# A change to a kernel

A Trainium2 kernel in raw Bass. Each change is traced through the code before it is run; then its result is given, and at the end why.

## The inputs

From the reference program:

~~~python
D_MODEL = 1024
BATCH = 1
SEQ = 1024
DEPTH = 1
LRU_WIDTH = 5 * D_MODEL // 4
LRU_BLOCKS = 16
LRU_BLOCK = LRU_WIDTH // LRU_BLOCKS
CONV_WIDTH = 4
LRU_C = 8.0
RW_HEAD = 64
RW_WIDTH = D_MODEL
RW_HEADS = RW_WIDTH // RW_HEAD
RW_DECAY_LORA = 64
RW_AAA_LORA = 64
RW_MV_LORA = 32
RW_GATE_LORA = 160
RW_LN_EPS = 64e-5
ATT_HEAD = 64
ATT_HEADS = D_MODEL // ATT_HEAD
ATT_KV_HEADS = ATT_HEADS // 4
ATT_GROUP = ATT_HEADS // ATT_KV_HEADS
ATT_WIDTH = ATT_HEADS * ATT_HEAD
KV_WIDTH = ATT_KV_HEADS * ATT_HEAD
WINDOW = 128
BLOCK = 128
D_FF = -(-8 * D_MODEL // (3 * 256)) * 256
N_BRANCH = 3
RMS_EPS = 1e-6
QK_EPS = 1e-6
NEG_INF = -1e30
RW_SIZES = (RW_WIDTH, RW_WIDTH, RW_WIDTH, RW_DECAY_LORA, RW_AAA_LORA, RW_GATE_LORA)
RW_COLS = sum(RW_SIZES)
RW_POINTS = tuple(int(v) for v in np.cumsum(RW_SIZES)[:-1])
IN_SIZES = (LRU_WIDTH, LRU_WIDTH, RW_COLS, ATT_WIDTH, KV_WIDTH, KV_WIDTH, N_BRANCH * D_MODEL)
IN_COLS = sum(IN_SIZES)
~~~

The reference program's inputs, by name, type and shape:

~~~text
x: float32 [1, 1024, 1024]
c: float32 [1, 1024]
w_ada: float32 [1, 1024, 6144]
b_ada: float32 [1, 6144]
w_in: float32 [1, 1024, 10528]
conv_w: float32 [1, 4, 1280]
conv_b: float32 [1, 1280]
lru_wa: float32 [1, 16, 80, 80]
lru_ba: float32 [1, 1280]
lru_wx: float32 [1, 16, 80, 80]
lru_bx: float32 [1, 1280]
lru_lambda: float32 [1, 1280]
w_lru_o: float32 [1, 1280, 1024]
rw_mu: float32 [1, 3360]
rw_w0: float32 [1, 1024]
rw_w2: float32 [1, 64, 1024]
rw_a0: float32 [1, 1024]
rw_a2: float32 [1, 64, 1024]
rw_g2: float32 [1, 160, 1024]
rw_kk: float32 [1, 1024]
rw_ka: float32 [1, 1024]
rw_rk: float32 [1, 1024]
rw_ln_w: float32 [1, 1024]
rw_ln_b: float32 [1, 1024]
rw_v0: float32 [0, 1024]
rw_v1: float32 [0, 1024, 32]
rw_v2: float32 [0, 32, 1024]
w_rw_o: float32 [1, 1024, 1024]
q_gain: float32 [1, 64]
k_gain: float32 [1, 64]
sinks: float32 [1, 16]
w_att_o: float32 [1, 1024, 1024]
w_out: float32 [1, 1024, 1024]
w_ffn_in: float32 [1, 1024, 5632]
w_ffn_out: float32 [1, 2816, 1024]
~~~

## The kernel

This version passes the check below. Parts that the changes do not touch are left out, as marked.

~~~python
import math
from contextlib import ExitStack
import numpy as np
import concourse.bass as bass
from concourse import mybir
F32 = mybir.dt.float32
F32R = mybir.dt.float32r
I32 = mybir.dt.int32
ALU = mybir.AluOpType
ACT = mybir.ActivationFunctionType
AX = mybir.AxisListType
P = 128
T = 1024
D = 1024
KT = D // P
# ... lines 16 to 23 left out
CHUNK = 64
# ... lines 25 to 40 left out
MOD_SH1, MOD_SC1, MOD_G1, MOD_SH2, MOD_SC2, MOD_G2, MOD_N = range(0, 56, 8)
# ... lines 42 to 54 left out
def constants():
# ... lines 56 to 69 left out
    for lv in range(LEVELS):
        s = 2 ** lv
        at = C_LV + 2 * lv * CHUNK
# ... lines 73 to 87 left out
class Block:
    def __init__(self, name, c, i=0):
        at = BASE[name] + c
        self.slot = at % 2
        self.before = i * PER[name] + at
        self.loads = i * (PER[name] // 2) + at // 2 - STREAM_START // 2
def build(nc, a, out):
    ctx = ExitStack()
    with ctx:
# ... lines 97 to 103 left out
        x_hi = sb("x_hi", [P, KT, T], F32R)
        x_lo = sb("x_lo", [P, KT, T], F32R)
        w_raw = sb("w_raw", [P, 2, 1024])
        w_hi = sb("w_hi", [P, 2, 1024], F32R)
        w_lo = sb("w_lo", [P, 2, 1024], F32R)
# ... lines 109 to 113 left out
        mod = sb("mod", [P, 56])
        small = sb("small", [P, 96])
        ARENA = 25472
        arena = sb("arena", [P, ARENA])
        ps = ctx.enter_context(nc.psum_tensor("ps", [P, 8, 512], F32))
        ident = keep[:, C_ID:C_ID + P]
        headsum = keep[:, C_BD:C_BD + P]
        ones = keep[:, C_ONE:C_ONE + P]
        def carve(sizes):
            at, got = 0, {}
# ... lines 124 to 128 left out
        def pair_of(slot):
            return ps[:, 2 * slot:2 * slot + 2, :]
        def halves(ap):
            return ap.rearrange("p (h n) -> p h n", h=2)
# ... lines 133 to 136 left out
        s_wsplit = sem("weights_split")
        s_dense = sem("dense_done")
        s_yb, s_gst, s_ya = (sem(n) for n in ("y_b_stored", "gate_stored", "y_a_stored"))
        s_yc = [sem(f"y_c_stored_{t}") for t in range(2)]
        stream_sems = [s_dense, s_whi, s_wsplit]
        engine_sems = {"pe": [s_dense], "act": [s_yb, s_gst, s_ya, *s_yc], "dve": [], "pool": [s_whi, s_wsplit]}
        def made_by(engine, *names):
            got = [sem(n) for n in names]
            engine_sems[engine] += got
            return got if len(got) > 1 else got[0]
# ... lines 147 to 157 left out
        h_pe, h_tmp, h_hi, h_lo = made_by("pe", "xnT_done"), made_by("dve", "h_ready"), made_by("act", "h_high"), made_by("dve", "h_low")
# ... lines 159 to 162 left out
        def upto(n):
            return max(n, 0) + 1 if isinstance(n, int) else n + 1
# ... lines 165 to 167 left out
        def load_block(sp, blk, src, width):
            n = src.shape[1] * width
            dst = w_raw[:, blk.slot, 0:n].rearrange("p (k m) -> p k m", m=width)
            sp.wait_ge(s_wsplit, upto(blk.before - 1))
            wait_alone(sp)
            sp.dma_start(dst, src).then_inc(s_w[blk.slot], 16)
        def split_block(pool, blk, n):
            raw, hi, lo = (t[:, blk.slot, 0:n] for t in (w_raw, w_hi, w_lo))
            pool.wait_ge(s_w[blk.slot], blk.loads * 16 + 16)
            pool.wait_ge(s_dense, upto(blk.before - 1))
            wait_alone(pool)
            nc.gpsimd.tensor_copy(hi, raw).then_inc(s_whi, 1)
            pool.wait_ge(s_whi, upto(blk.before + 1))
            nc.gpsimd.tensor_tensor(lo, raw, hi.bitcast(F32), ALU.subtract).then_inc(s_wsplit, 1)
        def three_passes(dst, w, x, first, last):
            (wh, wl), (xh, xl) = w, x
            n = len(dst)
            for m, (wp, xp) in enumerate(((wh, xh), (wh, xl), (wl, xh))):
# ... lines 186 to 192 stand in the diff
                if ready is not None:
# ... lines 194 to 203 stand in the diff
            return w[:, bass.ds(c0, n)].rearrange("(k p) m -> p k m", p=P)
        st0 = carve([("row_rw", P), ("row_lru", P), ("row_mod", P), ("xs", 8 * D), ("tmp", 2 * T), ("acc", 2 * 1024),
                     ("ada", ADA_SLOTS * 1024)])
        ada_w0 = st0["ada"].rearrange("p (s m) -> p s m", s=ADA_SLOTS)
        ada_acc0 = st0["acc"].rearrange("p (s m) -> p s m", s=2)
        row_rw, row_lru, row_mod = st0["row_rw"], st0["row_lru"], st0["row_mod"]
        xs = st0["xs"].rearrange("p (t d) -> p t d", t=8)
        h_tmpb = st0["tmp"].rearrange("p (s n) -> p s n", s=2)
        sq0 = st0["tmp"].rearrange("p (s n) -> p s n", s=2)
        sumsq, rstd = small[:, 0:8], small[:, 8:16]
        sinks_b = small[:, 16:32]
        gains = small[:, 32:34]
        rate, rate2 = small[:, 34:34 + LRU_T], small[:, 50:50 + LRU_T]
# ... lines 217 to 231 left out
        def load_gains(sp):
            for col, name in ((0, "q_gain"), (1, "k_gain")):
                for h in range(2):
                    sp.dma_start(gains[64 * h:64 * h + 64, col:col + 1], a[name].rearrange("a (n o) -> n (a o)", o=1)).then_inc(gain_sem, 16)
# ... lines 236 to 248 left out
        AM_BA, AM_BR, AM_KA, AM_KR = range(4)
# ... lines 250 to 257 left out
        def bank(B, n, rows=slice(0, P)):
# ... lines 259 to 291 left out
        ADA_PHASE = 4
# ... lines 293 to 318 left out
        squares = at_["sq"].rearrange("p (s n) -> p s n", s=2)
# ... lines 320 to 322 left out
        t_half, t_ns, t_vt, t_kt, t_sc, t_pt, t_o = made_by(
            "pe", "projection_half_done", "norm_sums_done", "kv_transposed", "k_transposed_back", "scores_done", "probs_transposed", "attention_out_done")
        t_cp, t_sq, t_rt, t_v, t_e, t_ptc, t_oc, t_k2 = made_by(
            "act", "projection_copied", "head_squares", "head_root", "kv_ready", "exp_done", "probs_t_ready", "attention_out_ready", "k_ready")
        t_rc, t_n, t_d, t_p, t_z, t_dc = made_by("dve", "head_rsqrt", "k_normed", "softmax_steps", "probs_ready", "att_zeroed", "denominator_steps")
        mg = carve([("x2", KT * T), ("mix", KT * T), ("gt", 2 * T), ("t", 2 * T), ("pad", 1536), ("yraw", 2 * T), ("more", T)])
        assert 20 * T + 1536 >= 12296 + 6 * T + 3 * 9 * P and LRU_ARENA <= ARENA
        x2 = mg["x2"].rearrange("p (k n) -> p k n", k=KT)
        mix = mg["mix"].rearrange("p (k n) -> p k n", k=KT)
        yraw = [mg["yraw"][:, 0:T], mg["yraw"][:, T:2 * T], mg["more"]]
        Y_SLOTS = len(yraw)
        x_in = mg["pad"][:, 0:T]
        gtl = mg["gt"].rearrange("p (s n) -> p s n", s=2)
        mt = mg["t"].rearrange("p (s n) -> p s n", s=2)
        x2_acc, x2_diag = gtl[:, 0, :], gtl[:, 1, :].rearrange("p (b n) -> p b n", b=8)
        s_y = [sem(f"y_tile_loaded_{k}") for k in range(Y_SLOTS)]
        s_g = [sem("gate_tile_loaded_0"), sem("gate_tile_loaded_1")]
        s_x2, s_out = sem("x_loaded_again"), sem("out_stored")
# ... lines 341 to 347 stand in the diff
        HALF = KT // 2
        NY = sum(kts for _, kts, *_ in BR)
        Y0 = [sum(kts for _, kts, *_ in BR[:g]) for g in range(len(BR))]
        M_EV = {nm: 1 if gi is None else 2 for nm, _, _, _, _, gi in BR}
        FIRST_GATED = 2
        FIRST_WITH_X, X_BLOCKS = 3, (1, 5)
        Y_TICKS = {ALL - UNITS - 3: (0, 1), ALL - UNITS - 2: (2, 3)}
        EARLY = UNITS // 2
# ... lines 356 to 364 left out
        lam_s = made_by("dve", "lambda_steps")
# ... lines 366 to 369 left out
        PREP = ("L", "mid", "df", "ff", "Lc", "before", "kk", "gain", "k", "b", "rk", "al", "rt", "bt", "kt")
# ... lines 371 to 389 left out
        def _(sp):
# ... lines 391 to 396 left out
            for part, (n0, n1) in enumerate(ADA_PARTS):
                for n in range(n0, n1):
# ... lines 399 to 401 left out
                    sp.dma_start(ada_w0[:, n % ADA_SLOTS, :], src).then_inc(s_ada[part], 16)
# ... lines 403 to 423 left out
            with sp.Fori(0, TURNS["lru"]) as g:
                for c, (kind, j) in enumerate(LRU_ORDER):
# ... lines 426 to 435 left out
                    if c in (4, 6, 8, 9):
                        first = ADA_PHASE * (4, 6, 8, 9).index(c)
# ... lines 438 to 442 left out
            for gg in range(GROUPS):
                b = Block("att", 3 * gg)
                dst = w_raw[:, b.slot, :].rearrange("p (k s m) -> p k s m", k=KT, s=2)
                sp.wait_ge(s_wsplit, upto(b.before - 1))
                for s in range(2):
                    src = cols(w_in, COL_K + 256 * s + HEAD * gg, HEAD)
                    sp.dma_start(dst[:, :, s, :], src).then_inc(s_w[b.slot] if s else s_kfirst, 16)
# ... lines 450 to 455 left out
            def load_y(g, part):
                if g < len(BR):
                    _, kts, _, row0, y, _ = BR[g]
                    for k in range(kts)[part]:
                        n = Y0[g] + k
                        sp.wait_ge(m_lo, upto(n - Y_SLOTS + 1))
                        sp.dma_start(yraw[n % Y_SLOTS], y[row0 + k * P:row0 + (k + 1) * P, :]).then_inc(s_y[n % Y_SLOTS], 16)
            def load_x(t):
                if t == 0:
                    sp.wait_ge(t_oc, upto(ALL))
                else:
                    sp.wait_ge(m_pe, upto(t))
                sp.dma_start(x_in, a["x"][0, t * P:(t + 1) * P, :]).then_inc(s_x2, 16)
            load_y(0, slice(0, 4))
            for g, (nm, kts, wname, row0, _, _) in enumerate(BR):
# ... lines 471 to 474 left out
                for part, (i0, i1) in enumerate(((0, 2), (2, 4))):
                    if g > 0:
                        load_y(g + 1, slice(0, Y_SLOTS) if part == 0 else slice(Y_SLOTS, 4))
                    if g >= FIRST_WITH_X:
                        load_x(2 * (g - FIRST_WITH_X) + part)
# ... lines 480 to 482 left out
                    if g == 0 and part == 0:
# ... lines 484 to 489 left out
            wf, wo = a["w_ffn_in"][0], a["w_ffn_out"][0]
            def load_up(blk, tile, part):
                load_block(sp, blk, cols(wf, part * FF + tile * P, P), P)
            def load_down(blk, turn, part):
                rows = wo[bass.ds(turn * (2 * P), 2 * P), part * 512:(part + 1) * 512].rearrange("(k p) m -> p k m", p=P)
                load_block(sp, blk, rows, 512)
            for part in range(2):
# ... lines 497 to 502 stand in the diff
                for part in range(2):
                    load_down(Block("ffn", 4 + part, i), i, part)
            for part in range(2):
                load_up(Block("ffn_last", part), 2 * TURNS["ffn"] + 1, part)
            for part in range(2):
                load_down(Block("ffn_last", 2 + part), TURNS["ffn"], part)
            for t in range(8):
                sp.wait_ge(m_o, upto(t + 1))
                sp.dma_start(out[0, t * P:(t + 1) * P, :], mix[:, t, :]).then_inc(s_out, 16)
            sp.wait_ge(s_out, 8 * 16)
        @blockctx.gpsimd
        def _(pool):
            seed(pool, "pool")
            def split_turns(name, sizes):
                with pool.Fori(0, TURNS[name]) as i:
                    for c, n in enumerate(sizes):
                        split_block(pool, Block(name, c, i), n)
            for c, n in enumerate((1024, 1024, 256)):
# ... lines 521 to 544 left out
        def _(pe):
            mm = nc.tensor.matmul
# ... lines 547 to 569 left out
            for blk in lora:
                pe.wait_ge(s_wsplit, upto(blk.before + 1))
            pe.wait_ge(ada_out, upto(3))
            for k in range(KT):
# ... lines 574 to 577 left out
                for blk in lora:
# ... lines 579 to 581 left out
                    if k == KT - 1:
                        ins.then_inc(s_dense, 1)
# ... lines 584 to 817 left out
            def q_norms(gg):
                pe.wait_ge(t_sq, upto(2 * gg + 2))
                pe.wait_ge(t_k2, upto(2 * gg + 2))
                for t in range(2):
                    for n in range(8):
                        at = t * 16 + n * 2
# ... lines 824 to 839 left out
            def turn_probs(U):
# ... lines 841 to 844 left out
                for h in range(2):
                    for nn in range(2):
                        for kb in range(2):
                            at = (2 * nn + kb) * P
                            ins = pe.transpose(ps[:, BANK_P + h, at:at + P], asc[:, U % 3, h, nn, kb * P:(kb + 1) * P], ident)
                ins.then_inc(t_pt, 1)
            def weigh_values(U):
# ... lines 852 to 854 left out
                for nn in range(2):
                    for kb in range(2):
                        for h, hp in enumerate(HEADS):
                            at = h * 512 + (2 * nn + kb) * P
# ... lines 859 to 861 left out
            def branch_part(step):
                m, h, k = step // 8, step // 4 % 2, step % 4
                blk = Block("oa0", m % 2, m // 2)
                if k == 0:
                    pe.wait_ge(s_wsplit, upto(blk.before + 1))
                    pe.wait_ge(t_cp, upto(6 * GROUPS + 2 * m + h - 1))
                pe.wait_ge(m_lo, upto(Y0[0] + k + 1))
# ... lines 869 to 871 left out
                if k == 3:
                    ins.then_inc(s_dense if h else t_half, 1)
# ... lines 874 to 915 left out
            def x_tokens(t):
# ... lines 917 to 921 left out
                ins.then_inc(m_pe, 1)
            for g, (nm, kts, *_) in enumerate(BR):
                for m in range(8):
# ... lines 925 to 929 left out
                    dense(pe, Block(nm, m % 2, m // 2), tiles=kts, first=HALF * (g % 2), ready=(m_lo, Y0[g], 1))
                    if g >= FIRST_WITH_X and m in X_BLOCKS:
                        x_tokens(2 * (g - FIRST_WITH_X) + X_BLOCKS.index(m))
            for half in range(2):
                first = (HALF * (len(BR) % 2) + HALF * half) % KT
                for i in range(4):
                    for c in range(2):
                        if half == 0 and i == 0:
                            pe.wait_ge(m_ev, upto(first_step(8 * len(BR) - 2 + c)))
# ... lines 939 to 961 stand in the diff
                    blk = Block(name, c0 + m // 4, i)
                    if m % 4 == 0:
                        pe.wait_ge(s_wsplit, upto(blk.before + 1))
                    if m < 2:
                        pe.wait_ge(m_dn, upto(turn * 8))
                    else:
                        pe.wait_ge(m_dn, upto(turn * 8 + m - 1))
                    dst = [ps[:, 4 + 2 * (m % 2) + h, :] for h in range(2)]
                    for k in range(FF_GROUP):
                        at = k * 512 + (m % 4) * P
                        w = [t[:, blk.slot, at:at + P] for t in (w_hi, w_lo)]
# ... lines 973 to 991 stand in the diff
            down("ffn_last", 2, 0, TURNS["ffn"])
            pe.wait_ge(m_dn, upto((TURNS["ffn"] + 1) * 8))
            for t in range(8):
                if t >= 2:
                    pe.wait_ge(m_o, upto(t - 1))
                for k in range(KT):
                    ins = pe.transpose(ps[:, 4 + 2 * (t % 2) + k // 4, (k % 4) * P:(k % 4 + 1) * P], x2[:, k, t * P:(t + 1) * P], ident)
                ins.then_inc(m_op, 1)
        @blockctx.scalar
        def _(act):
# ... lines 1002 to 1008 left out
            fn(mod[:, 48:56], mod[:, 48:56], ACT.Silu).then_inc(p0_act, 1)
# ... lines 1010 to 1017 left out
            fn(rstd, sumsq, ACT.Sqrt, scale=1.0 / D, bias=eps_rms).then_inc(p0_act, 1)
            act.wait_ge(p0_dve, upto(9))
            for t in range(8):
                fn(xs[:, t, :], xs[:, t, :], ACT.Copy, scale=rstd[:, t:t + 1]).then_inc(p0_act, 1)
            act.wait_ge(lam_s, upto(2))
            fn(rate2, rate, ACT.Exp, scale=-1.0).then_inc(p0_act, 1)
            for k in range(KT):
                act.wait_ge(h_tmp, upto(k + 1))
                fn(x_hi[:, k, :], h_tmpb[:, k % 2, :], ACT.Copy).then_inc(h_hi, 1)
            xp = rw["xp"]
            def copy_stream(blk, count, mixed, width=P):
                act.wait_ge(s_dense, upto(blk.before + 1))
                act.wait_ge(v_mix, upto(mixed))
                fn(halves(xp[0:width, 1:T + 1]), ps[0:width, 2 * blk.slot:2 * blk.slot + 2, :], ACT.Copy).then_inc(a_xp, 1)
# ... lines 1032 to 1040 left out
            with act.Fori(0, PAIRS) as i:
# ... lines 1042 to 1044 left out
                def gate(c):
                    blk = Block("rwkv", 3 + c, i)
                    act.wait_ge(s_dense, upto(blk.before + 1))
                    act.wait_ge(s_gst, upto(i * 48 + c * 16))
                    fn(halves(rw["gs"]), pair_of(blk.slot), ACT.Sigmoid).then_inc(a_gate, 1)
# ... lines 1050 to 1053 left out
                fn(halves(rw["sig"]), ps[:, 4:6, :], ACT.Sigmoid, bias=par(PR_W0)).then_inc(a_sa, 1)
                fn(halves(rw["A"]), ps[:, 6:8, :], ACT.Sigmoid, bias=par(PR_A0)).then_inc(a_sa, 1)
                act.wait_ge(v_c, upto(i * VC + PREP.index("ff") + 1))
                fn(rw["ff"], rw["df"][:, 0:CHUNKS], ACT.Exp, scale=-DECAY).then_inc(a_f, 1)
                act.wait_ge(v_c, upto(i * VC + PREP.index("before") + 1))
                fn(rw["sig"], rw["sig"], ACT.Exp, scale=-DECAY).then_inc(a_exp, 1)
                act.wait_ge(s_yb, upto(i * 16))
                fn(rw["t2"], rw["L"], ACT.Exp, scale=-DECAY).then_inc(a_exp, 1)
                act.wait_ge(a_exp, upto(i * 3 + 2))
                fn(rw["L"], rw["L"], ACT.Exp, scale=DECAY).then_inc(a_exp, 1)
# ... lines 1064 to 1068 left out
                fn(halves(rw["g"]), ps[:, 6:8, :], ACT.Copy).then_inc(a_g, 1)
                gate(0)
                gate(1)
                for B in range(2):
                    act.wait_ge(r_tk, upto(i * 2 + B + 1))
                    for h, hp in enumerate(HEADS):
                        src = ps[0:64, 4 * B:4 * B + 4, :].rearrange("p j (q h n) -> p j q h n", q=4, h=2)[:, :, :, h, :]
                        fn(tk[hp, B * BATCH:(B + 1) * BATCH:2, :, :], src, ACT.Copy).then_inc(a_tk, 1)
                for B in range(2):
                    act.wait_ge(r_ak, upto(i * 2 + B + 1))
                    fn(am[:, batch(B), AM_KA, :], bank(B, 1), ACT.Copy).then_inc(a_ak, 1)
                for lv in range(1, LEVELS):
                    for B in range(2):
                        act.wait_ge(r_y1, upto(y1_count(i, lv, B)))
                        fn(blocks_of(y1[:, batch(B), :], lv, 0), blocks_of(bank(B, 2), lv, 0), ACT.Copy).then_inc(a_y1, 1)
# ... lines 1084 to 1086 left out
                fn(rw["yv"], rw["yv"], ACT.Sqrt, scale=1.0 / RW_H, bias=eps_ln).then_inc(a_yr, 1)
                gate(2)
                act.wait_ge(r_yt, upto(i + 1))
                for h, hp in enumerate(HEADS):
                    src = ps[0:64, 4:6, :].rearrange("p b (j h n) -> p (b j) h n", j=4, h=2)[:, :, h, :]
                    fn(rw["t2"][hp, :].rearrange("p (j c n) -> p j c n", j=8, c=2)[:, :, 0, :], src, ACT.Copy).then_inc(a_yt, 1)
# ... lines 1093 to 1098 left out
            for g in range(TURNS["lru"]):
                for c, (kind, j) in enumerate(LRU_ORDER):
                    blk = Block("lru", c, g)
                    lp = lambda row: lru_par[:, bass.ds(g * LRU_G + (row + j), 1)]
                    if kind == "x":
                        act.wait_ge(s_dense, upto(blk.before + 1))
                        act.wait_ge(l_cv, upto(g * (4 * LRU_G) + 4 * j))
                        act.wait_ge(l_z, upto(1))
                        fn(halves(lr["xp"][:, 3:T + 3]), pair_of(blk.slot), ACT.Copy).then_inc(l_ev, 1)
# ... lines 1108 to 1110 left out
                    if j + 1 < LRU_G:
                        fn(halo[0:64, j % 2, :], xa_t[0:64, j + 1, :], ACT.Copy).then_inc(l_halo, 1)
                    if j > 0:
                        fn(halo[64:128, j % 2, :], xa_t[64:128, j - 1, :], ACT.Copy).then_inc(l_halo, 1)
                    if g + j > 0:
                        store_y(g * LRU_G + j - 1)
                    act.wait_ge(s_dense, upto(blk.before + 1))
                    act.wait_ge(l_out, upto(g * LRU_G + j))
                    fn(halves(lr["gy"]), pair_of(blk.slot), ACT.Gelu_apprx_tanh).then_inc(l_ev, 1)
# ... lines 1120 to 1140 left out
            def copy_part(m, h):
# ... lines 1142 to 1144 left out
                else:
                    act.wait_ge(s_dense, upto(blk.before + 1))
                act.wait_ge(t_sc, upto((GROUPS - 1) * UNITS))
                fn(p0[:, m, h * 512:(h + 1) * 512], ps[:, BANK_D + h, :], ACT.Copy).then_inc(t_cp, 1)
# ... lines 1149 to 1152 left out
            def kv_tokens(gg, hb):
# ... lines 1154 to 1156 left out
                fn(akv[:, gg % 3, 1 + 4 * hb:5 + 4 * hb, :], ps[:, BANK_X, :].rearrange("p (b d) -> p b d", b=4), ACT.Copy).then_inc(t_v, 1)
            def k_root(gg):
                act.wait_ge(t_n, upto(3 * gg + 2))
                fn(rk[:, gg % 2, :], at_["kss"], ACT.Sqrt, scale=1.0 / HEAD, bias=eps_qk).then_inc(t_rt, 1)
            def k_scaled(gg, hb):
# ... lines 1162 to 1164 left out
                fn(ak[:, gg % 2, P + hb * 512:P + (hb + 1) * 512], ps[:, BANK_X, :], ACT.Copy, scale=at_["gk"]).then_inc(t_k2, 1)
            def q_root(gg):
                act.wait_ge(t_ns, upto(gg + 1))
                act.wait_ge(t_d, upto((gg - 1) * UNITS * 5))
                fn(rq[:, gg % 2, :, :, :].rearrange("p t n h -> p (t n h)"), ps[:, BANK_X, 0:32], ACT.Sqrt, scale=1.0 / HEAD, bias=eps_qk).then_inc(t_rt, 1)
# ... lines 1170 to 1178 left out
            def probs_copy(U):
                act.wait_ge(t_pt, upto(U + 1))
                act.wait_ge(t_o, upto(U - 1))
                fn(halves(apt[:, U % 2, :]), ps[:, BANK_P:BANK_P + 2, :], ACT.Copy).then_inc(t_ptc, 1)
            def out_copy(U):
# ... lines 1184 to 1187 left out
                fn(ayc[:, t, n0 * P:(n0 + 2) * P], ps[:, BANK_O, 0:256], ACT.Copy).then_inc(t_oc, 1)
# ... lines 1189 to 1191 left out
            def high_y(g, k):
                act.wait_ge(s_dense, upto(Block(BR[max(g - 1, 0)][0], 0).before))
                n = Y0[g] + k
                act.wait_ge(s_y[n % Y_SLOTS], 16 * (n // Y_SLOTS + 1))
                fn(x_hi[:, HALF * (g % 2) + k, :], yraw[n % Y_SLOTS], ACT.Copy).then_inc(m_hi, 1)
# ... lines 1197 to 1237 left out
            def gate_tile(g, m):
                nm, gi = BR[g][0], BR[g][5]
                act.wait_ge(m_ev, upto(EV0[nm] + (m - 1) * M_EV[nm] if m >= 2 else EV0[nm] - (1 - m) * M_EV[BR[g - 1][0]]))
                act.dma_start(gtl[:, m % 2, :], gates[gi * D + m * P:gi * D + (m + 1) * P, :]).then_inc(s_g[m % 2], 16)
            def x_channels(t):
                act.wait_ge(m_ev, upto(EV0[BR[FIRST_WITH_X][0]]))
                act.wait_ge(m_pe, upto(t + 1))
                fn(x2[:, :, t * P:(t + 1) * P], ps[:, 4 + 2 * (t % 2):6 + 2 * (t % 2), :].rearrange("p b (k n) -> p (b k) n", n=P), ACT.Copy).then_inc(m_xt, 1)
            def high_mix(m):
                act.wait_ge(m_ev, upto(EV0["ob1"] + M_EV["ob1"] * (m + 1)))
                fn(x_hi[:, (HALF * (len(BR) % 2) + m) % KT, :], mix[:, m, :], ACT.Copy).then_inc(m_hi, 1)
            act.wait_ge(s_gst, upto(PAIRS * 48))
            for g in range(len(BR)):
# ... lines 1251 to 1256 left out
                else:
                    act.wait_ge(s_dense, upto(Block("ob1", 0).before))
                for m in range(2, 8):
                    if g >= FIRST_GATED:
                        gate_tile(g, m)
                    if g + 1 < len(BR):
                        for k in range(Y_SLOTS, BR[g + 1][1]) if m == 2 else ():
                            high_y(g + 1, k)
                    elif m < HALF + 2:
                        high_mix(m - 2)
                    if g >= FIRST_WITH_X and m - 2 in X_BLOCKS:
                        x_channels(2 * (g - FIRST_WITH_X) + X_BLOCKS.index(m - 2))
# ... lines 1269 to 1284 stand in the diff
                fn(halves(gtl[:, 0, :]), pair_of(blk.slot), ACT.Silu).then_inc(m_sil, 1)
# ... lines 1286 to 1292 stand in the diff
                hidden_high(i * 2 + 1, 1)
                hidden(Block("ffn", 2, i), i * 2 + 2, 0)
                act.wait_ge(s_dense, upto(Block("ffn", 5, i).before + 1))
                hidden_high(i * 2 + 2, 0)
            hidden(Block("ffn_last", 0), 2 * TURNS["ffn"] + 1, 1)
            hidden_high(2 * TURNS["ffn"] + 1, 1)
            for t in range(8):
                act.wait_ge(m_op, upto(t + 1))
                fn(halves(mix[:, t, :]), ps[:, 4 + 2 * (t % 2):6 + 2 * (t % 2), :], ACT.Copy).then_inc(m_o, 1)
        @blockctx.vector
        def _(dve):
# ... lines 1304 to 1313 left out
            step(v.tensor_copy(mod[:, :], ps[:, 6, 0:56]))
            step(v.memset(eps_rms, 1e-6))
            step(v.tensor_scalar(mod[:, MOD_SC1:MOD_SC1 + 8], mod[:, MOD_SC1:MOD_SC1 + 8], 1.0, None, ALU.add))
            for k, dst in enumerate((rw_par, lru_par)):
# ... lines 1318 to 1325 left out
            for part, (n0, n1) in enumerate(ADA_PARTS):
                for n in range(n0, n1):
                    c_k, acc = mod[:, 48 + n // 2:49 + n // 2], ada_acc0[:, n % 2, :]
                    if n == n0:
                        dve.wait_ge(s_ada[part], 16 * (n1 - n0))
# ... lines 1331 to 1339 left out
            def ada_add(part):
                c0, c1 = ADA_COLS[part]
                dve.wait_ge(ada_pe, upto(part + 1))
                v.tensor_tensor(mod[:, c0:c1], ps[:, part, c0:c1], mod[:, c0:c1], ALU.add).then_inc(ada_out, 1)
# ... lines 1344 to 1346 left out
            def modulate(k):
# ... lines 1348 to 1350 left out
                v.tensor_scalar(halves(h_tmpb[:, k % 2, :]), pair_of(2 + k % 2), mod[:, MOD_SC1 + k:MOD_SC1 + k + 1], mod[:, MOD_SH1 + k:MOD_SH1 + k + 1],
                                ALU.mult, ALU.add).then_inc(h_tmp, 1)
            modulate(0)
            ada_add(2)
            for k in range(KT):
# ... lines 1356 to 1360 left out
                v.tensor_tensor(x_lo[:, k, :], h_tmpb[:, k % 2, :], x_hi[:, k, :].bitcast(F32), ALU.subtract).then_inc(h_lo, 1)
# ... lines 1362 to 1368 left out
            def mix_stream(copied, mixed, dst, mu, width=P):
                dve.wait_ge(a_xp, upto(copied))
                x0, x1 = xp[0:width, 0:T], xp[0:width, 1:T + 1]
                v.tensor_tensor(dst, x0, x1, ALU.subtract).then_inc(v_mix, 1)
                dve.wait_ge(v_mix, upto(mixed + 1))
                v.scalar_tensor_tensor(dst, dst, mu, x1, ALU.mult, ALU.add).then_inc(v_mix, 1)
# ... lines 1375 to 1404 left out
            with dve.Fori(0, PAIRS) as i:
# ... lines 1406 to 1425 left out
                prep("before", v.tensor_tensor(sig, L, sig, ALU.subtract))
# ... lines 1427 to 1457 left out
                for k in range(4):
# ... lines 1459 to 1462 left out
                    if k % 2 == 1:
                        B = k // 2
                        part = am[:, batch(B), AM_BA, :]
# ... lines 1466 to 1500 left out
                def after(ins):
# ... lines 1502 to 1598 left out
            def k_sums(gg):
# ... lines 1600 to 1605 left out
                v.tensor_reduce(at_["kss"], kk3, AX.X, ALU.add).then_inc(t_n, 1)
# ... lines 1607 to 1617 left out
            def peaks(U):
# ... lines 1619 to 1627 left out
                v.tensor_tensor(sc, ps[:, BANK_S:BANK_S + 2, :].rearrange("p h (n k) -> p h n k", n=2), mask, ALU.add).then_inc(t_d, 1)
# ... lines 1629 to 1636 left out
                v.tensor_tensor(sm[:, SM_SINK, :, :], by_sink(sinks_b, gg, t), neg, ALU.add).then_inc(t_d, 1)
            def divide(U):
                sm, sc = asm[:, U % 4, :, :, :], asc[:, U % 3, :, :, :]
                dve.wait_ge(t_e, upto(U * 5 + 5))
                v.tensor_tensor(sm[:, SM_DEN, :, :], sm[:, SM_SUM, :, :], sm[:, SM_SINK, :, :], ALU.add).then_inc(t_dc, 1)
# ... lines 1642 to 1645 left out
            def low_y(g, k):
                at = HALF * (g % 2) + k
                dve.wait_ge(m_hi, upto(Y0[g] + k + 1))
                v.tensor_tensor(x_lo[:, at, :], yraw[(Y0[g] + k) % Y_SLOTS], x_hi[:, at, :].bitcast(F32), ALU.subtract).then_inc(m_lo, 1)
# ... lines 1650 to 1668 left out
            v.tensor_scalar(mod[:, MOD_SC2:MOD_SC2 + 8], mod[:, MOD_SC2:MOD_SC2 + 8], 1.0, None, ALU.add).then_inc(ada_fix, 1)
# ... lines 1670 to 1672 left out
            def low_mix(m):
                at = (HALF * (len(BR) % 2) + m) % KT
                dve.wait_ge(m_hi, upto(NY + m + 1))
                v.tensor_tensor(x_lo[:, at, :], mix[:, m, :], x_hi[:, at, :].bitcast(F32), ALU.subtract).then_inc(m_lo, 1)
            for g, (nm, kts, _, _, _, gi) in enumerate(BR):
                for m in range(8):
# ... lines 1679 to 1687 left out
                    partial, acc, t = x2[:, m, :], mix[:, m, :], mt[:, m % 2, :]
                    m0 = EV0[nm] + m * M_EV[nm]
                    dve.wait_ge(s_dense, upto(blk.before + 1))
                    if nm == "oa0":
                        v.tensor_copy(halves(partial), pair_of(blk.slot)).then_inc(m_ev, 1)
                    elif gi is None:
                        if m == 0:
                            dve.wait_ge(t_cp, upto(6 * GROUPS + 2 * EARLY))
                        v.tensor_tensor(halves(partial), pair_of(blk.slot), halves(p0[:, m, :] if m < EARLY else partial), ALU.add).then_inc(m_ev, 1)
                    elif g == FIRST_GATED:
                        v.tensor_tensor(halves(t), pair_of(blk.slot), halves(partial), ALU.add).then_inc(m_ev, 1)
                        dve.wait_ge(m_ev, upto(m0 + 1))
                        dve.wait_ge(s_g[m % 2], 16 * (m // 2 + 1))
                        v.tensor_tensor(acc, t, gtl[:, m % 2, :], ALU.mult).then_inc(m_ev, 1)
                    else:
                        dve.wait_ge(s_g[m % 2], 16 * (4 * (g - FIRST_GATED) + m // 2 + 1))
                        v.tensor_tensor(halves(t), pair_of(blk.slot), halves(gtl[:, m % 2, :]), ALU.mult).then_inc(m_ev, 1)
                        dve.wait_ge(m_ev, upto(m0 + 1))
                        v.tensor_tensor(acc, acc, t, ALU.add).then_inc(m_ev, 1)
            def residual(half, m):
                blk = Block(f"wout{half}", m % 2, m // 2)
                dve.wait_ge(s_dense, upto(blk.before + 1))
                r = halves(x2[:, m, :])
                v.scalar_tensor_tensor(r, pair_of(blk.slot), mod[:, MOD_G1 + m:MOD_G1 + m + 1], r, ALU.mult, ALU.add).then_inc(m_res, 1)
            dve.wait_ge(m_xt, upto(8))
            for m in range(HALF):
                residual(0, m)
                low_mix(HALF + m)
# ... lines 1716 to 1727 stand in the diff
            v.reciprocal(rstd, rstd).then_inc(m_n, 1)
            dve.wait_ge(m_n, upto(7))
            for b in range(8):
# ... lines 1731 to 1736 stand in the diff
                if k + 1 < KT:
# ... lines 1738 to 1745 stand in the diff
                v.tensor_tensor(halves(mt[:, t, :]), pair_of(blk.slot), halves(gtl[:, 0, :]), ALU.mult).then_inc(m_act, 1)
            def hidden_low(tile, t):
                dve.wait_ge(m_act, upto(tile + 1))
                dve.wait_ge(m_hh, upto(tile + 1))
                v.tensor_tensor(hid_lo[:, t, :], mt[:, t, :], hid_hi[:, t, :].bitcast(F32), ALU.subtract).then_inc(m_hl, 1)
            def add_down(name, c0, i, turn):
                for m in range(8):
                    if m % 4 == 3:
                        dve.wait_ge(s_dense, upto(Block(name, c0 + m // 4, i).before + 1))
                    else:
                        dve.wait_ge(m_dd, upto(turn * 6 + m - m // 4 + 1))
                    if m == 0:
# ... lines 1758 to 1764 stand in the diff
                hidden_low(i * 2 + 1, 1)
                product(Block("ffn", 3, i), i * 2 + 2, 0)
                add_down("ffn", 4, i, i)
                hidden_low(i * 2 + 2, 0)
            product(Block("ffn_last", 1), 2 * TURNS["ffn"] + 1, 1)
            hidden_low(2 * TURNS["ffn"] + 1, 1)
            add_down("ffn_last", 2, 0, TURNS["ffn"])
# ... lines 1772 to 1788 left out
~~~

## The check

Each version is built for the chip and then run in the instruction-level simulator with its race detector on. The run must end, and the outputs must be finite and agree with the reference within bounds. A version can fail by a data race, a semaphore race, a deadlock, NaN or inf, wrong values, a read of memory that it has not written, or a refusal by the build. The simulator fills memory that was never written with NaN and refuses most reads of bytes that still belong to an earlier tile.

## Change 1, to the kernel above

~~~diff
--- before.py
+++ after.py
@@ -186,7 +186,7 @@
                 for h in range(n):
                     ins = nc.tensor.matmul(dst[h], wp, xp[h], start=first and m == 0, stop=last and m == 2)
             return ins
-        def dense(pe, blk, width=P, tiles=KT, first=0, ready=None, after=None):
+        def dense(pe, blk, width=P, tiles=KT, first=0, ready=None, after=None, used=None):
             pe.wait_ge(s_wsplit, upto(blk.before + 1))
             dst = [ps[0:width, 2 * blk.slot + h, :] for h in range(2)]
             for k in range(tiles):
@@ -194,10 +194,12 @@
                     made, before, steps = ready
                     pe.wait_ge(made, upto(before + (k + 1) * steps))
                 w = [t[:, blk.slot, k * width:(k + 1) * width] for t in (w_hi, w_lo)]
-                x = [[t[:, first + k, h * 512:(h + 1) * 512] for h in range(2)] for t in (x_hi, x_lo)]
+                x = [[t[:, (first + k) % KT, h * 512:(h + 1) * 512] for h in range(2)] for t in (x_hi, x_lo)]
                 ins = three_passes(dst, w, x, k == 0, k == tiles - 1)
                 if k == tiles - 1:
                     ins.then_inc(s_dense, 1)
+                elif used is not None:
+                    ins.then_inc(used, 1)
                 if after is not None:
                     after(k)
         def cols(w, c0, n):
@@ -341,7 +343,8 @@
         m_hi, m_sq, m_rt, m_sil, m_hh, m_o = made_by("act", "operand_high", "x2_squared", "x2_root", "silu_ready", "hidden_high", "out_copied")
         m_lo, m_ev, m_xt, m_res, m_n, m_xn, m_nh, m_act, m_hl, m_dn = made_by(
             "dve", "operand_low", "merge_steps", "xT_ready", "residual_ready", "x2_norm_steps", "h2_scaled", "h2_ready", "hidden_ready", "hidden_low", "down_added")
-        m_pe, m_ss, m_dd, m_op = made_by("pe", "xT_done", "x2_sums_done", "down_done", "out_transposed")
+        m_pe, m_ss, m_dd, m_op, m_used = made_by("pe", "xT_done", "x2_sums_done", "down_done", "out_transposed", "unscaled_tile_used")
+        sh_col, factor = small[:, 60:62], mix[:, 0, :]
         BR = [("oa0", 4, "w_lru_o", 0, y_a, None), ("oa1", 3, "w_lru_o", 512, y_a, None), ("oa2", 3, "w_lru_o", 896, y_a, 0),
               ("oc0", 4, "w_att_o", 0, y_c, 2), ("oc1", 4, "w_att_o", 512, y_c, 2),
               ("ob0", 4, "w_rw_o", 0, y_b, 1), ("ob1", 4, "w_rw_o", 512, y_b, 1)]
@@ -497,6 +500,7 @@
                 load_up(Block("ffn_first", part), 0, part)
             with sp.Fori(0, TURNS["ffn"]) as i:
                 for part in range(2):
+                    sp.wait_ge(m_ss, upto(3 + part))
                     load_up(Block("ffn", part, i), i * 2 + 1, part)
                 for part in range(2):
                     load_up(Block("ffn", 2 + part, i), i * 2 + 2, part)
@@ -939,23 +943,45 @@
                         else:
                             pe.wait_ge(m_res, upto(half * 8 + i * 2 + c - 1))
                         dense(pe, Block(f"wout{half}", c, i), tiles=HALF, first=first, ready=(m_lo, NY + HALF * half, 1))
-            for n, sq in enumerate((x2_acc, mt[:, 0, :], mt[:, 1, :])):
-                if n == 0:
-                    pe.wait_ge(m_n, upto(5))
-                else:
-                    pe.wait_ge(m_sq, upto(KT - 2 + n))
+            def token_sums():
+                for n, sq in enumerate((x2_acc, mt[:, 0, :], mt[:, 1, :])):
+                    if n == 0:
+                        pe.wait_ge(m_n, upto(5))
+                    else:
+                        pe.wait_ge(m_sq, upto(KT - 2 + n))
+                    for b in range(8):
+                        ins = mm(ps[:, 4, n * 8 + b:n * 8 + b + 1], sq[:, b * P:(b + 1) * P], ones[:, 0:1], start=True, stop=True)
+                ins.then_inc(m_ss, 1)
+            def token_factors():
                 for b in range(8):
-                    ins = mm(ps[:, 4, n * 8 + b:n * 8 + b + 1], sq[:, b * P:(b + 1) * P], ones[:, 0:1], start=True, stop=True)
-            ins.then_inc(m_ss, 1)
-            for b in range(8):
-                pe.wait_ge(m_n, upto(8 + b))
-                ins = mm(ps[:, 6 + b // 4, b % 4 * P:(b % 4 + 1) * P], ones, x2_diag[:, b, :], start=True, stop=True)
-            ins.then_inc(m_ss, 1)
-            def up(blk_gate, blk_up, tile):
+                    pe.wait_ge(m_n, upto(8 + b))
+                    ins = mm(ps[:, 6 + b // 4, b % 4 * P:(b % 4 + 1) * P], ones, x2_diag[:, b, :], start=True, stop=True)
+                ins.then_inc(m_ss, 1)
+            def shift_products(part):
+                blk = Block("ffn_first", part)
+                col = ps[:, 5, 0:1] if part == 0 else ps[:, 4, 24:25]
+                for k in range(KT):
+                    ins = mm(col, w_raw[:, blk.slot, k * P:(k + 1) * P], mod[:, MOD_SH2 + k:MOD_SH2 + k + 1], start=k == 0, stop=k == KT - 1)
+                ins.then_inc(m_ss, 1)
+            def among_first(k):
+                if k == 2:
+                    token_sums()
+                elif k == 6:
+                    token_factors()
+                elif k == 7:
+                    shift_products(0)
+            def among_second(k):
+                if k == 1:
+                    shift_products(1)
+            pe.wait_ge(m_res, upto(2 * KT - 1))
+            dense(pe, Block("ffn_first", 0), first=HALF, ready=(m_lo, NY + KT, 1), after=among_first)
+            pe.wait_ge(m_res, upto(2 * KT))
+            dense(pe, Block("ffn_first", 1), first=HALF, after=among_second, used=m_used)
+            def up(blk_gate, blk_up, tile, ready=None):
                 pe.wait_ge(m_sil, upto(tile))
-                dense(pe, blk_gate)
+                dense(pe, blk_gate, first=HALF, ready=ready)
                 pe.wait_ge(m_act, upto(tile))
-                dense(pe, blk_up)
+                dense(pe, blk_up, first=HALF)
             def down(name, c0, i, turn):
                 pe.wait_ge(m_hl, upto(turn * 2 + 2))
                 for m in range(8):
@@ -973,19 +999,8 @@
                         x = [[t[:, k, h * 512:(h + 1) * 512] for h in range(2)] for t in (hid_hi, hid_lo)]
                         ins = three_passes(dst, w, x, k == 0, k == FF_GROUP - 1)
                     ins.then_inc(s_dense if m % 4 == 3 else m_dd, 1)
-            first_two = [Block("ffn_first", part) for part in range(2)]
-            for blk in first_two:
-                pe.wait_ge(s_wsplit, upto(blk.before + 1))
-            for k in range(KT):
-                pe.wait_ge(m_nh, upto(k + 1))
-                for blk in first_two:
-                    w = [t[:, blk.slot, k * P:(k + 1) * P] for t in (w_hi, w_lo)]
-                    x = [[t[:, k, h * 512:(h + 1) * 512] for h in range(2)] for t in (x_hi, x_lo)]
-                    ins = three_passes([ps[:, 2 * blk.slot + h, :] for h in range(2)], w, x, k == 0, k == KT - 1)
-                    if k == KT - 1:
-                        ins.then_inc(s_dense, 1)
             with pe.Fori(0, TURNS["ffn"]) as i:
-                up(Block("ffn", 0, i), Block("ffn", 1, i), i * 2 + 1)
+                up(Block("ffn", 0, i), Block("ffn", 1, i), i * 2 + 1, ready=(m_nh, 0, 1))
                 up(Block("ffn", 2, i), Block("ffn", 3, i), i * 2 + 2)
                 down("ffn", 4, i, i)
             up(Block("ffn_last", 0), Block("ffn_last", 1), 2 * TURNS["ffn"] + 1)
@@ -1269,16 +1284,33 @@
             act.wait_ge(s_dense, upto(Block("wout0", 0).before))
             for m in range(HALF, KT):
                 high_mix(m)
+            def high_unscaled(k):
+                fn(x_hi[:, (HALF + k) % KT, :], x2[:, k, :], ACT.Copy, scale=mod[:, MOD_SC2 + k:MOD_SC2 + k + 1]).then_inc(m_hi, 1)
+            act.wait_ge(s_dense, upto(Block("wout1", 0).before))
             for k in range(KT):
                 act.wait_ge(m_res, upto(KT + k + 1))
                 if k >= 3:
                     act.wait_ge(m_n, upto(min(k - 2, 5)))
                 fn(x2_acc if k == 0 else mt[:, k % 2, :], x2[:, k, :], ACT.Square).then_inc(m_sq, 1)
+                if k < HALF:
+                    high_unscaled(k)
+            act.wait_ge(s_dense, upto(Block("ffn_first", 0).before))
+            for k in range(HALF, KT):
+                high_unscaled(k)
             act.wait_ge(m_n, upto(6))
             fn(rstd, sumsq, ACT.Sqrt, scale=1.0 / D, bias=eps_rms).then_inc(m_rt, 1)
+            act.wait_ge(m_ss, upto(2))
+            fn(halves(factor), ps[:, 6:8, :], ACT.Copy).then_inc(m_rt, 1)
             for k in range(KT):
                 act.wait_ge(m_xn, upto(k + 1))
-                fn(x_hi[:, k, :], mt[:, k % 2, :], ACT.Identity, bias=mod[:, MOD_SH2 + k:MOD_SH2 + k + 1]).then_inc(m_hi, 1)
+                if k < KT - 1:
+                    act.wait_ge(m_used, upto(k + 1))
+                else:
+                    act.wait_ge(s_dense, upto(Block("ffn_first", 1).before + 1))
+                fn(x_hi[:, (HALF + k) % KT, :], mt[:, k % 2, :], ACT.Identity, bias=mod[:, MOD_SH2 + k:MOD_SH2 + k + 1]).then_inc(m_hi, 1)
+                if k == 2:
+                    act.wait_ge(m_n, upto(17))
+                    fn(gtl[:, 0, :], gtl[:, 1, :], ACT.Silu, bias=sh_col[:, 0:1]).then_inc(m_sil, 1)
             def hidden(blk, tile, t):
                 act.wait_ge(s_dense, upto(blk.before + 1))
                 act.wait_ge(m_act, upto(tile))
@@ -1286,7 +1318,6 @@
             def hidden_high(tile, t):
                 act.wait_ge(m_act, upto(tile + 1))
                 fn(hid_hi[:, t, :], mt[:, t, :], ACT.Copy).then_inc(m_hh, 1)
-            hidden(Block("ffn_first", 0), 0, 0)
             hidden_high(0, 0)
             with act.Fori(0, TURNS["ffn"]) as i:
                 hidden(Block("ffn", 0, i), i * 2 + 1, 1)
@@ -1716,12 +1747,20 @@
             for m in range(HALF, KT):
                 residual(0, m)
             dve.wait_ge(m_res, upto(8))
+            def low_unscaled(k):
+                dve.wait_ge(m_hi, upto(NY + KT + k + 1))
+                at = (HALF + k) % KT
+                v.scalar_tensor_tensor(x_lo[:, at, :], x2[:, k, :], mod[:, MOD_SC2 + k:MOD_SC2 + k + 1], x_hi[:, at, :].bitcast(F32), ALU.mult, ALU.subtract).then_inc(m_lo, 1)
             for m in range(KT):
                 residual(1, m)
+                if 1 <= m <= HALF:
+                    low_unscaled(m - 1)
                 if 2 <= m < 7:
                     dve.wait_ge(m_sq, upto(m))
                     dve.wait_ge(m_n, upto(m - 2))
                     v.tensor_tensor(x2_acc, x2_acc, mt[:, (m - 1) % 2, :], ALU.add).then_inc(m_n, 1)
+            for k in range(HALF, KT):
+                low_unscaled(k)
             dve.wait_ge(m_ss, upto(1))
             v.tensor_reduce(sumsq, ps[:, 4, 0:24].rearrange("p (s b) -> p b s", s=3), AX.X, ALU.add).then_inc(m_n, 1)
             dve.wait_ge(m_rt, upto(1))
@@ -1731,6 +1770,22 @@
                 v.tensor_scalar(x2_diag[:, b, :], ident, rstd[:, b:b + 1], None, ALU.mult).then_inc(m_n, 1)
             def normed(k):
                 v.scalar_tensor_tensor(halves(mt[:, k % 2, :]), halves(x2[:, k, :]), mod[:, MOD_SC2 + k:MOD_SC2 + k + 1], ps[:, 6:8, :], ALU.mult, ALU.mult).then_inc(m_xn, 1)
+            def first_gate():
+                dve.wait_ge(m_ss, upto(3))
+                dve.wait_ge(m_rt, upto(2))
+                v.tensor_copy(sh_col[:, 0:1], ps[:, 5, 0:1]).then_inc(m_n, 1)
+                blk = Block("ffn_first", 0)
+                dve.wait_ge(s_dense, upto(blk.before + 1))
+                v.tensor_tensor(halves(gtl[:, 1, :]), pair_of(blk.slot), halves(factor), ALU.mult).then_inc(m_n, 1)
+            def first_product():
+                dve.wait_ge(m_ss, upto(4))
+                v.tensor_copy(sh_col[:, 1:2], ps[:, 4, 24:25]).then_inc(m_n, 1)
+                blk = Block("ffn_first", 1)
+                dve.wait_ge(s_dense, upto(blk.before + 1))
+                dve.wait_ge(m_sil, upto(1))
+                v.tensor_tensor(halves(gtl[:, 1, :]), pair_of(blk.slot), halves(factor), ALU.mult).then_inc(m_n, 1)
+                dve.wait_ge(m_n, upto(19))
+                v.scalar_tensor_tensor(mt[:, 0, :], gtl[:, 1, :], sh_col[:, 1:2], gtl[:, 0, :], ALU.add, ALU.mult).then_inc(m_act, 1)
             dve.wait_ge(m_ss, upto(2))
             normed(0)
             for k in range(KT):
@@ -1738,8 +1793,13 @@
                     if k >= 1:
                         dve.wait_ge(m_nh, upto(k))
                     normed(k + 1)
-                dve.wait_ge(m_hi, upto(NY + KT + k + 1))
-                v.scalar_tensor_tensor(x_lo[:, k, :], mt[:, k % 2, :], mod[:, MOD_SH2 + k:MOD_SH2 + k + 1], x_hi[:, k, :].bitcast(F32), ALU.add, ALU.subtract).then_inc(m_nh, 1)
+                dve.wait_ge(m_hi, upto(NY + 2 * KT + k + 1))
+                v.scalar_tensor_tensor(x_lo[:, (HALF + k) % KT, :], mt[:, k % 2, :], mod[:, MOD_SH2 + k:MOD_SH2 + k + 1], x_hi[:, (HALF + k) % KT, :].bitcast(F32), ALU.add, ALU.subtract).then_inc(m_nh, 1)
+                if k == 1:
+                    first_gate()
+                elif k == KT - 2:
+                    dve.wait_ge(m_nh, upto(k + 1))
+                    first_product()
             def product(blk, tile, t):
                 dve.wait_ge(s_dense, upto(blk.before + 1))
                 dve.wait_ge(m_sil, upto(tile + 1))
@@ -1758,7 +1818,6 @@
                         dve.wait_ge(m_dn, upto(turn * 8))
                     r = halves(x2[:, m, :])
                     v.scalar_tensor_tensor(r, ps[:, 4 + 2 * (m % 2):6 + 2 * (m % 2), :], mod[:, MOD_G2 + m:MOD_G2 + m + 1], r, ALU.mult, ALU.add).then_inc(m_dn, 1)
-            product(Block("ffn_first", 1), 0, 0)
             hidden_low(0, 0)
             with dve.Fori(0, TURNS["ffn"]) as i:
                 product(Block("ffn", 1, i), i * 2 + 1, 1)
~~~

### Trace

1. The diff in order.
 - `dense` gains `used`, and its operand index wraps with `% KT`.
 - New semaphore `m_used`, `sh_col = small[:, 60:62]`, and `factor = mix[:, 0, :]`.
 - SP waits `m_ss` at `3 + part` before each `ffn` up-load.
 - PE: sums, factors and shift products sit inside two `ffn_first` denses. Shift columns go to PSUM banks 5 and 4, and all up-projections use `first=HALF`.
 - ACT: eight `high_unscaled` writes, a `factor` copy from banks 6-7, guarded overwrites of `x_hi`, and a Silu at k == 2. The old `hidden("ffn_first")` is gone.
 - DVE: eight `low_unscaled`, `first_gate` and `first_product`. The old `product("ffn_first")` is gone.

2. NY = 4+3+3+4+4+4+4 = 26, and BR has 7 entries. The mix tiles use slots (4+m)%8, so wout0 reads 4..7 and wout1 reads 0..3. `high_unscaled(0..3)` writes 4..7 after `Block("wout1", 0).before`, meaning all of wout0 is done. k = 4..7 writes 0..3 after `Block("ffn_first", 0).before`, meaning wout1 is done. `low_unscaled` waits `m_hi` at 34+k+1, so it inherits both orders and also `m_res` for `x2[:, k]`.

3. Can the interleaving lock up? At m=1 DVE runs residual(1,1) and then needs high 0. ACT needs only `m_res` 9 for it. At m=3 it needs high 2, which needs `m_res` 11, already made. At m=4 it needs high 3, behind `m_n` 1, made at m=2. ACT at k=7 needs `m_n` 5, made at m=6, and `m_res` 16. Highs 4..7 follow, then lows 4..7. No cycle here.

4. PE on `ffn_first` 0: `m_res` 15 means residual(1,6) has freed that slot's pair. `m_res` 16 frees the other pair before block 1. At k=2 the dense has waited `m_lo` 37, the third low. `token_sums` waits `m_n` 5, then `m_sq` 7 (square 6, mt 0) and 8 (square 7, mt 1). These need only wout1, which is finished. DVE then makes `m_n` 6 (reduce), 7 (reciprocal) and 8..15 (diagonals), while ACT supplies the root after high 7. At k=6 PE waits 8..15 and makes `m_ss` 2. At k=7 it makes `m_ss` 3, and in block 1 at k=1 `m_ss` 4.

5. Do interposed matmuls disturb the open group? The dense accumulates in banks 0-3 and the others use 4, 5, 6 and 7. The Trainium skill's PSUM page limits a start flag's clearing to one bank and the written quadrants, and only the bits. In bank 4, column 24 starts after the reduce of columns 0:24, since PE has seen `m_n` 8. DVE's read of bank 5 waits `m_ss` 3, while PE then writes only bank 4 and block 1's pair. Neither is a write against a read.

6. Raw weights: `shift_products` reads `w_raw[:, blk.slot, ...]`. The dense has waited `s_wsplit`, behind the load. The next load of that slot is `ffn` part 0 or 1, and SP now waits `m_ss` 3 or 4 there. In later turns the wait is already met. `w_raw` and `mod` are both F32, M=128 and N=1, like the existing sums. The result is W.T @ shift, one value per hidden row, which matches the layout of the dense output.

7. Arithmetic: the unscaled input is x2 times the adjusted SC2. `halves(factor)` carries rstd per token on every partition, from `ones` times diagonal. Multiplying the projection by it and adding `sh_col` equals projecting the normalized, shifted input. `scalar_tensor_tensor` computes (in0*scale)-hi for the low part, and (gate product + shift)*silu for the result. Values agree algebraically and each operand keeps a high and a low part.

8. Overwriting `x_hi`: ACT waits `m_xn` k+1 and `m_used` k+1. Block 1 increments `m_used` for k=0..6, and k=7 uses `s_dense`. The matmuls complete in program order by the TensorE page, so block 0 is finished too. `m_hi` for the low is 26+16+k+1, correct after eight mix tiles and eight unscaled ones. The first `ffn` dense waits `m_nh` k+1 and reads (4+k)%8, the same slots.

9. `first_gate` at k=1: xn is 3 and nh is 2. It waits `m_ss` 3 and `m_rt` 2, makes `m_n` 16 and, after `s_dense`, 17. ACT at k=2 needs xn 3, used 3 and then `m_n` 17, all produced without ACT's next step. `gtl[:, 1]` held diagonals read by PE before `m_ss` 2, and `gtl[:, 0]` held the sum read before `m_ss` 1. Both are free.

10. `first_product` at k=6: normed(7) has gone to mt 1. mt 0 held normed(6), and its readers are closed by `m_hi` 49 and `m_nh` 7. The `m_sil` 1 wait protects `gtl[:, 1]` against the Silu read, and `m_n` 19 closes its write. `m_act` becomes 1, then `hidden_high(0, 0)` reads mt 0. `up` for tile 1 waits `m_sil` 1 before slot pair 1 and `m_act` 1 before the other, so both DVE reads of those banks are over. The removed waits are replaced.

11. `factor` replaces mix tile 0. Its old readers were high_mix(0) and low_mix(0), both before ACT sees `m_n` 6. Its last reader precedes `m_act` 1, and the output copies come much later. Where `hid_hi` and the other `small` columns lie is left out. rate2 ends at 50+10=60, so `sh_col` begins just past it.

12. Banks 6 and 7: after `m_ss` 2 ACT runs `fn(halves(factor), ps[:, 6:8, :], ...)`, and DVE runs `normed(0)`, reading `ps[:, 6:8, :]`. Does anything order them? `m_rt` 2 is first awaited in `first_gate`, after normed(2), so nothing does. Both only read. The PSUM page says a ScalarE read beside a VectorE read of one bank and quadrant is a collision on hardware. Whether the simulator's detector flags two reads is not shown. As a memory race there is no writer: PE wrote both banks before `m_ss` 2, and `down` writes them only after `m_hl` 2.

13. Weighing: counts, slot rotation, groups and weight lifetime all close. The one open access is the unordered pair of reads of banks 6-7. It would be B if the check treats read against read as a bank conflict, and it overlaps on nearly any schedule. Race detection normally needs a writer, so a pass is more likely, with B the alternative. Among the other new accesses the riskiest is the early overwrite of `x_hi`, closed by `act.wait_ge(m_used, upto(k + 1))`.

Verdict before the run: it passes the check (chance of passing: 66 in 100).

### Result

The version failed with a data race.

~~~text
PsumBankConflict: PSUM bank conflict (core 0): Activation READ(ps) and the earlier DVE READ(ps) both use PSUM bank 6, partitions 0-31, and nothing orders them: the earlier instruction is DVE instruction #1383 and engine Activation is only synchronized with DVE instructions through #1381.
Prior Instruction I-12628 : DVE TensorScalarPtr out=[dt.float32@arena_set+19456:[[25472, 128], [1, 1024]]] in=[dt.float32@arena_set+1024:[[25472, 128], [1, 1024]], dt.float32@mod_set+33:[[56, 128], [1, 1]], dt.float32@ps_set+3072:[[4096, 128], [1, 1024]]] op0=AluOpType.mult reverse0=False op1=AluOpType.mult reverse1=False apply_transpose=False is_tensor_scalar_addr=False is_scalar_tensor_tensor=True is_tensor_tensor_scan=False negate_second_output=False  update:S[h2_scaled]++1
Current Instruction I-10539 : ACT Activation wait:S[x2_sums_done]>=3 out=[dt.float32@arena_set+8192:[[25472, 128], [1, 1024]]] in=[dt.float32@ps_set+3072:[[4096, 128], [1, 1024]], 0, 1, 0] func=ActivationFunctionType.Copy  update:S[x2_root]++1
~~~

## Trying a fix

Step 12 found this. ACT's `factor` copy (`x2_sums_done`>=3, writing arena+8192) reads bank 6; DVE #1383, mod+33, is `normed(1)`, while ACT knows DVE only through #1381. Waiting for `m_rt` 2 before `normed(0)` orders every `normed` read after that copy.

~~~diff
--- before.py
+++ after.py
@@ -1788,4 +1788,5 @@
                 v.scalar_tensor_tensor(mt[:, 0, :], gtl[:, 1, :], sh_col[:, 1:2], gtl[:, 0, :], ALU.add, ALU.mult).then_inc(m_act, 1)
             dve.wait_ge(m_ss, upto(2))
+            dve.wait_ge(m_rt, upto(2))
             normed(0)
             for k in range(KT):
~~~

The second `m_rt` increment is the copy's own completion, so all eight `normed` reads of banks 6 and 7 follow it. The copy needs only `m_ss` 2, whose diagonals DVE has already made, so no cycle arises and no count changes. What remains is a second fault in code the run had not reached, or a left-out use of `small[:, 60:62]` or of the memory behind `factor`. Chance of passing: 83 in 100.

The patched version passed the check.

The run confirms that one added wait clears the conflict and that no second fault shows in the check; the patched version was not run on a chip. The patch cures the fault: all `normed` reads follow the `factor` copy. It gives up the overlap of that copy with `normed(0)` and `normed(1)`, and leaves the wait on `m_rt` 2 in `first_gate` redundant. Nothing of the change is taken back.

## Why change 1 failed

The deciding rule is in the Trainium skill's PSUM page, and the check enforces it: two engines on one bank and quadrant at the same time collide even when both read, and the check reports such a pair when nothing orders it.

Before the change, only VectorE's `normed` steps read what the `ones` products had left in banks 6 and 7, so the wait on `m_ss` 2 was enough.

A chip would be harmed wherever the reads overlap: that page measured error 1004 and mostly wrong data for ScalarE read against VectorE read (this kernel on a chip: not run).

The trace in hindsight. Step 12 found the pair and rightly saw that nothing orders `normed(0)` and the copy. It even cited the page's rule that such reads collide. Step 13 then discounted it with "Race detection normally needs a writer", a belief with no source.

The result shows that the check reports such a pair as a data race. With the missing order already proved from `act.wait_ge(m_ss, upto(2))` and `dve.wait_ge(m_ss, upto(2))`, a data race was the better forecast.

`normed(1)` is as unordered as `normed(0)`. `normed(2)` is ordered: DVE issues it after waiting for `m_hi` 43, which ACT makes after the copy.

Two slips did not decide the case. Step 1 has SP wait on `m_ss` before each `ffn` up-load, but the wait stands only before blocks 0 and 1 of a turn. Step 7 writes "(gate product + shift)*silu", but the gate projection goes into the Silu, and the other factor is the projection of `Block("ffn_first", 1)` plus its shift.

The riskiest access named in step 13, the `x_hi` overwrite, was not the one that mattered. The other counts rechecked, such as `m_lo` 37 and `m_hi` 49, hold, and the patched version passes with them unchanged.

To carry over. When a change adds an access by one engine to a PSUM bank and quadrant that another engine also accesses, find the wait that puts one access after the other. A shared wait on the producer does not order them, and two reads already make a bank conflict.
